# A change to a kernel

A Trainium2 kernel in Tile. Each change is traced through the code before it is run; then its result is given, and at the end why.

## The inputs

From the reference program:

~~~python
D_MODEL = 1024
BATCH = 1
SEQ = 512
DEPTH = 2
GRID_W = 64
CTX_LEN = 256
NORM_EPS = 1e-6
RW_HEADS = 6
RW_HEAD_DIM = 64
RW_WIDTH = RW_HEADS * RW_HEAD_DIM
DECAY_LORA = 64
ICLR_LORA = 64
GATE_LORA = 128
RW_LN_EPS = 64e-5
MLA_HEADS = 6
Q_LORA = 384
KV_LORA = 256
NOPE_DIM = 64
ROPE_DIM = 32
V_DIM = 64
QK_DIM = NOPE_DIM + ROPE_DIM
MLA_WIDTH = MLA_HEADS * V_DIM
ROPE_BASE = 10000.0
Q_BLOCK = 128
FT_GROUPS = 4
FT_GROUP_DIM = 64
FT_WIDTH = FT_GROUPS * FT_GROUP_DIM
D_FF = 2816
N_BRANCH = 3
N_MOD = 6
RW_COLS = 3 * RW_WIDTH + 2 * DECAY_LORA + 2 * ICLR_LORA + GATE_LORA
RW_SPLITS = (RW_WIDTH, 2 * RW_WIDTH, 3 * RW_WIDTH,
             3 * RW_WIDTH + DECAY_LORA, 3 * RW_WIDTH + 2 * DECAY_LORA,
             3 * RW_WIDTH + 2 * DECAY_LORA + ICLR_LORA, 3 * RW_WIDTH + 2 * DECAY_LORA + 2 * ICLR_LORA)
MLA_COLS = Q_LORA + KV_LORA + ROPE_DIM
IN_COLS = RW_COLS + MLA_COLS + FT_WIDTH + N_BRANCH * D_MODEL
kernel_name = 'hybrid_rwkv7_mla_fnet_dit'
~~~

The reference program's inputs, by name, type and shape:

~~~text
x: float32 [1, 512, 1024]
c: float32 [1, 1024]
ctx: float32 [1, 256, 1024]
c_ctx: float32 [1024]
w_ada: float32 [2, 1024, 6144]
b_ada: float32 [2, 6144]
g_norm1: float32 [2, 1024]
g_norm2: float32 [2, 1024]
w_in: float32 [2, 1024, 5536]
rw_conv: float32 [2, 3, 1536]
rw_w0: float32 [2, 2, 384]
rw_w_up: float32 [2, 2, 64, 384]
rw_a0: float32 [2, 2, 384]
rw_a_up: float32 [2, 2, 64, 384]
rw_g_up: float32 [2, 128, 384]
rw_k_k: float32 [2, 384]
rw_k_a: float32 [2, 384]
rw_r_k: float32 [2, 6, 64]
rw_ln_w: float32 [2, 384]
rw_ln_b: float32 [2, 384]
mla_q_norm: float32 [2, 384]
w_uq: float32 [2, 384, 576]
mla_kv_norm: float32 [2, 256]
w_ukv: float32 [2, 256, 768]
q_gain: float32 [2, 96]
k_gain: float32 [2, 96]
w_branch_a: float32 [2, 384, 1024]
w_branch_b: float32 [2, 384, 1024]
w_branch_c: float32 [2, 256, 1024]
w_out: float32 [2, 1024, 1024]
ffn_conv: float32 [2, 3, 5632]
w_up: float32 [2, 1024, 5632]
w_down: float32 [2, 2816, 1024]
~~~

## The kernel

This version passes the check below. Parts that the changes do not touch are left out, as marked.

~~~python
from contextlib import ExitStack
import math
import numpy as np
import concourse.bass as bass
import concourse.tile as tile
from concourse import mybir
from concourse._compat import with_exitstack
F32 = mybir.dt.float32
F32R = mybir.dt.float32r
I32 = mybir.dt.int32
AF = mybir.ActivationFunctionType
ALU = mybir.AluOpType
AX = mybir.AxisListType
DEPTH = 2
D = 1024
LAT, CTX = 512, 256
T = LAT + CTX
KD = D // 128
RW_W = 384
RW_T = 12
NF = 22
HEADS = 6
QK = 96
CH = 64
SEG = 256
S_LAT = (0, LAT)
S_CTX = (LAT, T)
FGROUPS = ((0, 6), (6, 12), (12, 17), (17, 22))
PCOLS = (("b_ada", 48), ("g1", 8), ("g2", 8), ("cw", 36), ("w0", 6), ("a0", 6), ("kk", 3), ("ka", 3),
         ("rk", 3), ("lnw", 3), ("lnb", 3), ("qn", 3), ("kvn", 2), ("fw", 132))
POFF = {}
NPRM = 0
# ... lines 33 to 35 left out
CCOLS = (("ident", 128), ("ones", 128), ("blk", 128), ("hsel", 2), ("sel", 2), ("mask", 256), ("m8", 32),
         ("m16", 32), ("m32", 32), ("i32", 32), ("seq", 384), ("cos", 128),
         ("sin", 128), ("cs64", 256))
COFF = {}
NCST = 0
# ... lines 41 to 43 left out
DECAY_C = math.exp(-0.5)
RMS_EPS = 1e-6
WR_BUFS = 3
DEEP = 3
NP = (4, 6)
ADA0 = (14, 16)
ADAN = (2, 2)
ADA = [(l, j, hf) for l in range(2) for j in range(6) for hf in range(2)][4:]
ADAS = (ADA[:14], ADA[14:])
ADAF = ()
LEFT = (99, 0)
TAGF, TAGO = ("r", "r"), ("s", "r")
ROF = True
MFILL, AFILL = 2.5, 0.3
FIRST = (50, 1.0)
FILL = (0.7, 0.7)
PRE = 12.0
CUTS = dict(
# ... lines 62 to 66 left out
SCHED = dict(schedule_with_timeline_sim=True)
@with_exitstack
def hybrid_backbone_kernel(ctx: ExitStack, tc: tile.TileContext, A, out, dbg=None):
    nc = tc.nc
    V, S, P, TE = nc.vector, nc.scalar, nc.gpsimd, nc.tensor
    dbg = dbg or {}
    const = ctx.enter_context(tc.tile_pool(name="const", bufs=1))
    wpool = ctx.enter_context(tc.tile_pool(name="wpool", bufs=2))
    small = ctx.enter_context(tc.tile_pool(name="small", bufs=2))
    dram = ctx.enter_context(tc.tile_pool(name="dram", bufs=1, space=bass.MemoryType.DRAM))
    banks = {}
    def psum_phase(l, name):
        if banks:
            banks.pop("es").close()
            banks.clear()
        banks["es"] = ExitStack()
        for tag, bufs in CUTS[name]:
            banks[tag] = banks["es"].enter_context(tc.tile_pool(name=f"ps_{name}{l}_{tag}", bufs=bufs, space=bass.MemoryType.PSUM, reuse_waits="tile"))
    def psmm():
        return banks["mm"].tile([128, 1024], F32, tag="mm", name="mm")
    def pss(tag="s"):
        return banks[tag].tile([128, 512], F32, tag=tag, name=tag)
    psum_phase(0, "dense")
    cst = const.tile([128, NCST], F32, name="cst")
    nc.sync.dma_start(out=cst, in_=A["cst"])
    def C(name, n=None):
        o = COFF[name]
        w = dict(CCOLS)[name] if n is None else n
        return cst[:, o:o + w]
    ident, ones128, blk, hsel = C("ident"), C("ones"), C("blk"), C("hsel")
    prm = []
    for l in range(DEPTH):
        t = const.tile([128, NPRM], F32, name=f"prm{l}")
        nc.sync.dma_start(out=t, in_=A["prm"][l])
        prm.append(t)
    def Pm(l, name, i=0, n=1):
        o = POFF[name] + i
        return prm[l][:, o:o + n]
    gains = []
    for l in range(DEPTH):
        t = const.tile([128, 2, 32], F32, name=f"gain{l}")
        nc.sync.dma_start(out=t, in_=A["gains"][l][:, 64:96].partition_broadcast(128))
        gains.append(t)
    mod = [const.tile([128, 6, 8, 2], F32, name=f"mod{l}") for l in range(DEPTH)]
    gsc = [const.tile([128, 2, 8, 2], F32, name=f"gsc{l}") for l in range(DEPTH)]
    half = [const.tile([128, 12], F32, name=f"half{l}") for l in range(DEPTH)]
    kab = [const.tile([128, 6], F32, name=f"kab{l}") for l in range(DEPTH)]
# ... lines 114 to 117 left out
    ccol = const.tile([128, 8, 2], F32, name="ccol")
    nhalf = const.tile([128, 1], F32, name="nhalf")
    P.memset(nhalf, -0.5)
    cs32 = const.tile([128, 8, 32], F32, name="cs32")
# ... lines 122 to 127 left out
    t_dram = dram.tile([3, 8, 128, T], F32, name="t_dram")
    ya_dram = dram.tile([2, 3, 128, T], F32, name="ya_dram")
    yc_dram = dram.tile([2, 2, 128, T], F32, name="yc_dram")
    x_dram = dram.tile([8, 128, T], F32, name="x_dram")
    m_dram = dram.tile([8, 128, T], F32, name="m_dram")
    rws = dram.tile([12, 128, 2, 3, 64], F32, name="rws")
    rwx = dram.tile([2, 12, 128, 3, 3, 64], F32, name="rwx")
    v_tok = dram.tile([T, 2, 3, 64], F32, name="v_tok")
    y_dram = dram.tile([2, 3, 128, T], F32, name="y_dram")
    bv_dram = dram.tile([3, 128, T], F32, name="bv_dram")
    g_dram = dram.tile([3, 128, T], F32, name="g_dram")
    def rsqrt(v, n):
        i = small.tile([128, n], I32, tag="rsi", name="rsi", padded_shape=[128, 36])
        y = small.tile([128, n], F32, tag="rsy", name="rsy", padded_shape=[128, 36])
        t = small.tile([128, n], F32, tag="rst", name="rst", padded_shape=[128, 36])
        V.tensor_scalar(out=i, in0=v.bitcast(I32), scalar1=1, scalar2=None, op0=ALU.logical_shift_right)
        V.tensor_scalar(out=y.bitcast(I32), in0=i, scalar1=-1.0, scalar2=float(0x5f3759df), op0=ALU.mult, op1=ALU.add)
        for _ in range(3):
            V.tensor_tensor(out=t, in0=y, in1=y, op=ALU.mult)
            V.scalar_tensor_tensor(out=t, in0=v, scalar=-0.5, in1=t, op0=ALU.mult, op1=ALU.mult)
            V.scalar_tensor_tensor(out=y, in0=t, scalar=1.5, in1=y, op0=ALU.add, op1=ALU.mult)
        return y
    def split(raw, H, L):
        S.activation(out=H, in_=raw, func=AF.Copy)
        V.tensor_tensor(out=L, in0=raw, in1=H.bitcast(F32), op=ALU.subtract)
    def load_w(src, kt, pool=None):
        pool, r = (wpool, WR_BUFS) if pool is None else (pool, 2)
        raw = pool.tile([128, 8, 128], F32, tag="wr", name="wr", bufs=r)[:, :kt, :]
        H = pool.tile([128, 8, 128], F32R, tag="wh", name="wh", bufs=2)[:, :kt, :]
        L = pool.tile([128, 8, 128], F32R, tag="wl", name="wl", bufs=2)[:, :kt, :]
        nc.sync.dma_start(out=raw, in_=src)
        split(raw, H, L)
        return H, L
    def dense(src, kt, XH, XL, streams, order="pass"):
        return products([load_w(src, kt)], kt, XH, XL, [streams], order)[0]
    def products(Ws, kt, XH, XL, groups, order="pass"):
        out = [psmm() for _ in Ws]
        for streams in groups:
# ... lines 166 to 169 left out
            for ps, (WH, WL) in zip(out, Ws):
                three = ((WH, XH), (WL, XH), (WH, XL))
                for n, k, (a, b) in steps:
                    W, X = three[n]
                    TE.matmul(ps[:, a:b], lhsT=W[:, k, :], rhs=X[k][:, a:b], start=(k == 0 and n == 0), stop=(k == kt - 1 and n == 2))
        return out
    def span(streams):
        return min(a for a, _ in streams), max(b for _, b in streams)
    def conv(ps, w, streams, o):
        a, b = span(streams)
        S.activation(out=o[:, a:b], in_=ps[:, a:b], func=AF.Identity, scale=w[1])
        for a, b in streams:
            V.scalar_tensor_tensor(out=o[:, a + 1:b], in0=ps[:, a:b - 1], scalar=w[0], in1=o[:, a + 1:b], op0=ALU.mult, op1=ALU.add)
            V.scalar_tensor_tensor(out=o[:, a:b - 1], in0=ps[:, a + 1:b], scalar=w[2], in1=o[:, a:b - 1], op0=ALU.mult, op1=ALU.add)
    def ada_part(l, j, hf, tag="s", pool=None):
        def buf():
            if pool is None:
                w = wpool.tile([128, 8, 128], F32, tag="wr", name="wr", bufs=WR_BUFS)
            else:
                w = pool.tile([128, 8, 128], F32, tag="wa", name="wa", bufs=8)
            return w.rearrange("p a b -> p (a b)").rearrange("p (k n) -> p k n", n=512)
        ps = pss(tag)
# ... lines 192 to 200 left out
        ps = pss(tag)
# ... lines 202 to 210 left out
    def pool_on(es, name, side, bufs=1):
        return es.enter_context(tc.tile_pool(name=name, bufs=bufs, side=("left", "right")[side], reuse_waits="tile"))
    def near(es, l, name, bufs=1):
        return pool_on(es, name, l % 2, bufs)
    def far(es, l, name, bufs=1):
        return pool_on(es, name, 1 - l % 2, bufs)
    class Norm:
        def __init__(self, l, which, xs, hH, hL, pool):
            self.l, self.which, self.xs, self.h, self.pool = l, which, xs, (hH, hL), pool
            self.xg = [pool.tile([128, T], F32, tag=f"xg{k}", name=f"xg{k}", bufs=1) for k in range(KD)]
        def gain(self, src, k, a, b):
            s = 0 if a < LAT else 1
            S.activation(out=self.xg[k][:, a:b], in_=src[k][:, a:b], func=AF.Copy, scale=gsc[self.l][:, self.which, k, s:s + 1])
        def squares(self, a, b):
            acc = self.pool.tile([128, 512], F32, tag="nacc", name="nacc", bufs=2)[:, 0:b - a]
            for k in range(KD):
                if k == 0:
                    S.activation(out=acc, in_=self.xs[k][:, a:b], func=AF.Square)
                else:
                    sq = self.pool.tile([128, 512], F32, tag="nsq", name="nsq", bufs=2)[:, 0:b - a]
                    S.activation(out=sq, in_=self.xs[k][:, a:b], func=AF.Square)
                    V.tensor_tensor(out=acc, in0=acc, in1=sq, op=ALU.add)
            return acc
        def rstd(self, accs):
# ... lines 235 to 240 left out
            v = small.tile([128, 8], F32, tag="nv", name="nv")
# ... lines 242 to 244 left out
            for acc in accs:
                rb = pss()
                for t in range(acc.shape[1] // 128):
                    dg = small.tile([128, 128], F32, tag="diag", name="diag", bufs=2)
                    V.tensor_scalar(out=dg, in0=ident, scalar1=y[:, n:n + 1], scalar2=None, op0=ALU.mult)
                    TE.matmul(rb[:, t * 128:(t + 1) * 128], lhsT=ones128, rhs=dg, start=True, stop=True)
                    n += 1
                out.append(rb[:, 0:acc.shape[1]])
            return out
        def shift(self, k, a, b):
            s = 0 if a < LAT else 1
            S.activation(out=self.h[0][k][:, a:b], in_=self.xg[k][:, a:b], func=AF.Identity, bias=self.m(k, s))
        def low(self, k, a, b):
            s = 0 if a < LAT else 1
            V.scalar_tensor_tensor(out=self.h[1][k][:, a:b], in0=self.xg[k][:, a:b], scalar=self.m(k, s),
                                   in1=self.h[0][k][:, a:b].bitcast(F32), op0=ALU.add, op1=ALU.subtract)
        def m(self, k, s):
            return mod[self.l][:, 3 * self.which, k, s:s + 1]
        def part(self, a, b):
            acc = self.squares(a, b)
            for k in range(KD):
                self.gain(self.xs, k, a, b)
            rb, = self.rstd([acc])
            for k in range(KD):
                V.tensor_tensor(out=self.xg[k][:, a:b], in0=self.xg[k][:, a:b], in1=rb, op=ALU.mult)
                self.shift(k, a, b)
            for k in range(KD):
                self.low(k, a, b)
        def before_gain(self, parts):
            for (a, b), rb in zip(parts, self.rstd([self.squares(a, b) for a, b in parts])):
                for k in range(KD):
                    V.tensor_tensor(out=self.xs[k][:, a:b], in0=self.xs[k][:, a:b], in1=rb, op=ALU.mult)
        def after_gain(self, parts):
            for a, b in parts:
                s = 0 if a < LAT else 1
                for k in range(KD):
                    g = gsc[self.l][:, self.which, k, s:s + 1]
                    S.activation(out=self.h[0][k][:, a:b], in_=self.xs[k][:, a:b], func=AF.Identity, scale=g, bias=self.m(k, s))
                    V.tensor_scalar(out=self.xg[k][:, a:b], in0=self.xs[k][:, a:b], scalar1=g, scalar2=None, op0=ALU.mult)
                    self.low(k, a, b)
    def mla(l, last, others, load_y, fill):
        q_tiles = range(4) if last else range(6)
        with ExitStack() as e1, ExitStack() as e2:
            keep = near(e1, l, "mla_keep")
            work = near(e2, l, "mla_work")
            qT = keep.tile([QK, HEADS, len(q_tiles) * 128], F32, name="qT")
            kT = keep.tile([QK, HEADS, T], F32, name="kT")
            Vn = keep.tile([128, 6, 384], F32, name="Vn")
            def load_big(src, kt, n):
                H = work.tile([128, 1728], F32R, tag="mh", name="mh")[:, :kt * n].rearrange("p (k n) -> p k n", n=n)
                L = work.tile([128, 1728], F32R, tag="ml", name="ml")[:, :kt * n].rearrange("p (k n) -> p k n", n=n)
                st = 1024 // n
                for k in range(0, kt, st):
                    e = min(kt, k + st)
                    r = wpool.tile([128, 8, 128], F32, tag="wr", name="wr", bufs=WR_BUFS).rearrange("p a b -> p (a b)")[:, :(e - k) * n]
                    r = r.rearrange("p (k n) -> p k n", n=n)
                    nc.sync.dma_start(out=r, in_=src[:, k:e])
                    split(r, H[:, k:e], L[:, k:e])
                return H, L
            def proj(ps, t, XH, XL, WH, WL, kt, lo, hi, o):
                for k in range(kt):
                    for n, (X, W) in enumerate(((XH, WH), (XL, WH), (XH, WL))):
                        TE.matmul(ps[:, o:o + hi - lo], lhsT=X(k)[:, t * 128:(t + 1) * 128], rhs=W[:, k, lo:hi],
                                  start=(k == 0 and n == 0), stop=(k == kt - 1 and n == 2))
            def latent(o, kt, n, gname):
                w = n * 128
                cH = work.tile([128, 3, T], F32R, tag="cH", name="cH")
                cL = work.tile([128, 3, T], F32R, tag="cL", name="cL")
                ps = pss()
                for j in range(kt):
                    raw = work.tile([128, T], F32, tag="raw", name="raw", bufs=2)
                    nc.sync.dma_start(out=raw[:, 0:w], in_=m_dram[o + j][:, 0:w])
                    sq = work.tile([128, T], F32, tag=f"sq{j}", name=f"sq{j}")
                    S.activation(out=sq[:, 0:w], in_=raw[:, 0:w], func=AF.Square)
                    S.activation(out=cH[:, j, 0:w], in_=raw[:, 0:w], func=AF.Identity, scale=Pm(l, gname, j))
                    V.scalar_tensor_tensor(out=cL[:, j, 0:w], in0=raw[:, 0:w], scalar=Pm(l, gname, j), in1=cH[:, j, 0:w].bitcast(F32),
                                           op0=ALU.mult, op1=ALU.subtract)
                    if j > 0:
                        V.tensor_tensor(out=sq[:, 0:w], in0=sq[:, 0:w], in1=sq_[:, 0:w], op=ALU.add)
                    sq_ = sq
                for t in range(n):
                    TE.matmul(ps[:, t:t + 1], lhsT=sq_[:, t * 128:(t + 1) * 128], rhs=ones128[:, 0:1], start=True, stop=True)
                v = small.tile([128, 8], F32, tag="nv", name="nv")
                V.tensor_scalar(out=v[:, 0:n], in0=ps[:, 0:n], scalar1=1.0 / (128 * kt), scalar2=RMS_EPS, op0=ALU.mult, op1=ALU.add)
                y = rsqrt(v[:, 0:n], n)
                yc = small.tile([128, 8], F32, tag="yc", name="yc")
                V.tensor_copy(yc[:, 0:n], y)
                return (lambda k: cH[:, k, :]), (lambda k: cL[:, k, :]), yc
            gT = keep.tile([QK, 2], F32, name="gT")
            P.memset(gT, 1.0)
            nc.sync.dma_start(out=gT[0:64], in_=A["gains"][l].rearrange("g d -> d g")[0:64])
            tab = work.tile([128, 2, 2, 4, 32], F32, name="tab")
# ... lines 337 to 344 left out
            def rotate(x, n, cos, sin):
                sw = work.tile([128, HEADS, 32], F32, tag="sw", name="sw", bufs=2)[:, 0:n]
                for a in range(2):
                    o = slice(16 * a, 16 * a + 16)
                    V.tensor_tensor(out=halves(sw[:, :, o]), in0=halves(x[:, :, o])[:, :, ::-1, :],
                                    in1=halves(sin[:, :, o]).to_broadcast([128, n, 2, 8]), op=ALU.mult)
                V.tensor_tensor(out=x, in0=x, in1=cos.to_broadcast([128, n, 32]), op=ALU.mult)
                V.tensor_tensor(out=x, in0=x, in1=sw, op=ALU.add)
            def heads_out(t, f, gi, dst):
                for h0 in (0, 4):
                    h1 = min(HEADS, h0 + 4)
                    ps = pss()
                    for h in range(h0, h1):
                        TE.transpose(ps[0:QK, (h - h0) * 128:(h - h0 + 1) * 128], f[:, h, :], ident)
                    S.activation(out=dst[:, h0:h1, t * 128:(t + 1) * 128],
                                 in_=ps[0:QK, 0:(h1 - h0) * 128].rearrange("p (h t) -> p h t", t=128), func=AF.Copy, scale=gT[:, gi:gi + 1])
            kr = work.tile([128, 6, 32], F32, name="kr")
            ks = work.tile([128, 6, 1], F32, name="ks")
            raw = work.tile([128, T], F32, tag="raw", name="raw", bufs=2)
# ... lines 364 to 369 left out
            jk = work.tile([128, 576], F32, tag="jq", name="jk", bufs=2)[:, 0:192].rearrange("p (t c) -> p t c", t=6)
# ... lines 371 to 375 left out
            WH, WL = load_big(A["w_ukv"][l], 2, 768)
            kn = work.tile([128, 6, 384], F32, tag="kn", name="kn")
            hs = work.tile([128, 6, 6], F32, name="hs")
            for t in range(6):
# ... lines 380 to 382 left out
                jk = work.tile([128, 576], F32, tag="jq", name="jk", bufs=2)[:, 0:384]
# ... lines 384 to 392 left out
            for t in range(6):
                f = work.tile([128, HEADS, QK], F32, tag="f", name="f", bufs=2)
# ... lines 395 to 402 left out
            WH, WL = load_big(A["w_uq"][l], 3, 576)
            for t in q_tiles:
# ... lines 405 to 407 left out
                f = work.tile([128, HEADS, QK], F32, tag="f", name="f", bufs=2)
                jq = work.tile([128, HEADS, QK], F32, tag="jq", name="jq", bufs=2)
                pv = ps.rearrange("p (a c) -> p a c", a=2)[:, :, 0:288]
                S.activation(out=jq.rearrange("p (a h) d -> p a (h d)", a=2), in_=pv, func=AF.Square, scale=yc[:, t:t + 1])
                hq = small.tile([128, 6], F32, tag="hq", name="hq")
# ... lines 413 to 415 left out
                V.tensor_scalar(out=y, in0=y, scalar1=yc[:, t:t + 1], scalar2=None, op0=ALU.mult)
                yb = y.rearrange("p (a h) -> p a h", a=2).unsqueeze(3).to_broadcast([128, 2, 3, QK])
                V.tensor_tensor(out=f.rearrange("p (a h) d -> p a h d", a=2), in0=pv.rearrange("p a (h d) -> p a h d", d=QK), in1=yb, op=ALU.mult)
                if t < 4:
                    rotate(f[:, :, 64:96], HEADS, tab[:, 0, 0, t:t + 1], tab[:, 0, 1, t:t + 1])
                else:
                    V.tensor_tensor(out=f[:, :, 64:96], in0=f[:, :, 64:96], in1=gains[l][:, 0:1].to_broadcast([128, HEADS, 32]), op=ALU.mult)
                heads_out(t, f, 0, qT)
                fill()
            if others is not None:
                others()
            e2.close()
            yX = load_y()
            yBH, yBL = yX[1]
            work = near(e1, l, "mla_att")
            sc = QK ** -0.5
            for hp in range(3):
                for t in q_tiles:
# ... lines 434 to 436 left out
                    for p in range(2):
# ... lines 438 to 442 left out
                        mx = small.tile([128, 4], F32, tag="mx", name="mx", bufs=4)
                        V.tensor_reduce(out=mx[:, 0:1], in_=ps[:, k0:T], op=ALU.max, axis=AX.X)
                        V.tensor_scalar(out=mx[:, 1:2], in0=mx[:, 0:1], scalar1=-sc, scalar2=None, op0=ALU.mult)
                        pr = work.tile([128, T], F32, tag="pr", name="pr", bufs=2)
# ... lines 447 to 452 left out
                        pt = work.tile([128, T], F32, tag="pt", name="pt", bufs=4)
                        for e, (j0, j1) in enumerate(((0, 4), (4, 6))):
                            if j1 * 128 <= k0:
                                continue
                            pp = pss()
                            for j in range(j0, j1):
                                TE.transpose(pp[:, (j - j0) * 128:(j - j0 + 1) * 128], pr[:, j * 128:(j + 1) * 128], ident)
                            if e == 0:
                                S.activation(out=pt[:, j0 * 128:j1 * 128], in_=pp[:, 0:(j1 - j0) * 128], func=AF.Copy)
                            else:
                                V.tensor_copy(pt[:, j0 * 128:j1 * 128], pp[:, 0:(j1 - j0) * 128])
                        pts.append(pt)
                        fill(AFILL)
                    po = pss()
                    for j in kts:
                        for p in range(2):
                            h = 2 * hp + p
                            TE.matmul(po[64 * p:64 * p + 64, 0:128], lhsT=Vn[:, j, h * 64:(h + 1) * 64],
                                      rhs=pts[p][:, j * 128:(j + 1) * 128], start=(j == kts[0]), stop=(j == 5))
                    o = slice(t * 128, (t + 1) * 128)
                    S.activation(out=yBH[hp][:, o], in_=po[:, 0:128], func=AF.Copy)
                    V.tensor_tensor(out=yBL[hp][:, o], in0=po[:, 0:128], in1=yBH[hp][:, o].bitcast(F32), op=ALU.subtract)
        return yX
    def fourier(l, last, pool, dst, fill):
        streams = (S_LAT,) if last else (S_LAT, S_CTX)
# ... lines 478 to 480 left out
        for i in range(2):
            f = pool.tile([128, nt * 128], F32, name=f"fT{i}")
            nc.sync.dma_start(out=f, in_=m_dram[i][:, a0:b0])
            fT.append(f)
        mats = []
        for (a, b), name in zip(streams, ("dft_l", "dft_c")):
            m = pool.tile([128, 2, (b - a) // 128, b - a], F32, name=name)
            nc.sync.dma_start(out=m, in_=A[name])
            mats.append(m)
        z = pool.tile([128, nt, 512], F32, name="z")
        for t in range(nt):
            ps = pss(TAGF[l])
            for i in range(2):
                TE.matmul(ps[:, i * 256:(i + 1) * 256], lhsT=fT[i][:, t * 128:(t + 1) * 128], rhs=C("cs64"), start=True, stop=True)
            S.activation(out=z[:, t], in_=ps, func=AF.Copy)
            fill()
        for i in range(2):
            H, L = (pool.tile([128, nt * 128], F32R, tag=f"yC{q}", name=f"yC{q}", bufs=1) for q in range(2))
            for (a, b), m in zip(streams, mats):
                ps = pss(TAGF[l])[:, 0:b - a]
                n = (b - a) // 128
                for q in range(2):
                    for t in range(n):
                        TE.matmul(ps, lhsT=z[:, a // 128 + t, i * 256 + q * 128:i * 256 + (q + 1) * 128], rhs=m[:, q, t, :],
# ... lines 505 to 509 left out
    def gate_part(it, W, hH, hL, streams, pool):
        a0, b0 = span(streams)
        t = pool.tile([128, T], F32, tag="gt", name="gt")
        for a, b in streams:
            ps = pss("w")[:, 0:b - a]
            if it == ("m", 7):
                for n in range(4):
# ... lines 517 to 520 left out
            else:
                WH, WL = W
# ... lines 523 to 531 left out
    class Background:
        def __init__(self, l, items, hH, hL, streams, pool):
            self.l, self.items, self.h, self.streams, self.pool = l, list(items), (hH, hL), streams, pool
            self.due, self.gen, self.W, self.wp, self.slots = 0.0, None, {}, None, 0
        def weights(self, it):
            if it not in self.W:
                if it[0] == "g":
                    self.W[it] = load_w(A["w_g"][self.l, it[1] * 8 + it[2]], 8, self.wp)
                elif it[1] == 7:
                    raw = (self.wp or wpool).tile([128, 8, 128], F32, tag="wr", name="wr", bufs=2 if self.wp else WR_BUFS)
                    self.W[it] = raw.rearrange("p a b -> p (a b)")[:, 0:256].rearrange("p (k n) -> p k n", n=32)
                    nc.sync.dma_start(out=self.W[it], in_=A["w_kr"][self.l])
                else:
                    self.W[it] = load_w(A["w_m"][self.l, it[1]], 8, self.wp)
        def start(self, ahead=True):
            it = self.items.pop(0)
            if it[0] == "a":
                return ada_part(it[1], it[2], it[3], "w")
            self.weights(it)
            if ahead and self.items and self.items[0][0] != "a":
                self.weights(self.items[0])
            both = it[0] == "m" and it[1] > 4
            return gate_part(it, self.W.pop(it), *self.h, (S_LAT, S_CTX) if both else self.streams, self.pool)
        def take(self, n, pool):
            self.wp = pool
            for i in range(n):
                for _ in self.start(i < n - 1):
                    pass
            self.wp = None
        def run(self, us):
            self.due += us
            while self.due > 0:
                if self.gen is None:
                    if not self.items:
                        return
                    self.gen = self.start()
                n = next(self.gen, None)
                if n is None:
                    self.gen = None
                else:
                    self.due -= n
        def after(self, ins):
            self.slots += 1
            with tc.high_priority(), tc.issue_after(ins.ins):
                self.run(FIRST[1] if self.slots <= FIRST[0] else FILL[self.l])
        def drain(self, items=0):
            while len(self.items) > items:
                self.run(1.0)
            while self.gen is not None:
                if next(self.gen, None) is None:
                    self.gen = None
            self.due = 0.0
    def head_rstd(sq, a, b, scale, eps, pool, tag="s"):
        t0, t1 = a // 128, b // 128
        n = 2 * (t1 - t0)
        ps = pss(tag)
        for t in range(t0, t1):
            TE.matmul(ps[:, 2 * (t - t0):2 * (t - t0) + 2], lhsT=sq[:, t * 128:(t + 1) * 128], rhs=hsel, start=True, stop=True)
        v = small.tile([128, 12], F32, tag="hv", name="hv")
        V.tensor_scalar(out=v[:, 0:n], in0=ps[:, 0:n], scalar1=scale, scalar2=eps, op0=ALU.mult, op1=ALU.add)
        y = rsqrt(v[:, 0:n], n)
        rex = pool.tile([128, 12, 64], F32, tag="tmp2", name="rex", bufs=2)
# ... lines 594 to 603 left out
    def rwkv_project(l, last, W2, hH, hL, pool):
        both = (S_LAT, S_CTX)
        ystreams = (S_LAT,) if last else both
        ya, yb = span(ystreams)
        yo = (slice(None), slice(ya, yb))
        def taps(i):
            return [Pm(l, "cw", tap * RW_T + i) for tap in range(3)]
        def rwcol(i, streams, o):
            conv(dense(A["w_rw"][l, i], 8, hH, hL, streams), taps(i), streams, o)
        def tmp(name, bufs=1):
            return pool.tile([128, T], F32, tag=name, name=name, bufs=bufs)
        up = pool.tile([128, 3, RW_W], F32, name="up")
        nc.sync.dma_start(out=up, in_=A["lora"][l])
        wd, ad, sg = tmp("wd"), tmp("ad"), tmp("sg")
        for i, ps, o in zip((9, 10), products(W2, 8, hH, hL, [(r,) for r in both]), (wd, ad)):
# ... lines 619 to 624 left out
        def put(d, w, ct, t):
            P.dma_start(out=rwx[d, :, :, w, ct, :].rearrange("c p t -> p c t"), in_=c3(t))
        vn = pool.tile([128, 6, 2, 3, 64], F32, name="vn")
        def column(i, name, bufs, streams=both):
            o = tmp(name, bufs)
            rwcol(i, streams, o)
            return o
# ... lines 632 to 641 left out
            def lora(j, src, outs):
                for a, b in both:
                    pp = [pss(), pss()]
                    for d in range(2):
                        pd = slice(64 * d, 64 * d + 64)
                        TE.matmul(pp[d][:, 0:b - a], lhsT=up[pd, j, cs_], rhs=src[pd, a:b], start=True, stop=True)
                    for d in range(2):
                        i = 6 * j + 3 * d + ct
                        S.activation(out=outs[d][:, a:b], in_=pp[d][:, 0:b - a], func=AF.Tanh, scale=0.5, bias=half[l][:, i:i + 1])
# ... lines 651 to 673 left out
        def values(ct, v):
            for w0 in (0, 4):
                w1 = min(6, w0 + 4)
                ps = pss()
                for w in range(w0, w1):
                    TE.transpose(ps[:, (w - w0) * 128:(w - w0 + 1) * 128], v[:, w * 128:(w + 1) * 128], ident)
                S.activation(out=vn[:, w0:w1, :, ct, :], in_=ps[:, 0:(w1 - w0) * 128].rearrange("p (w q i) -> p w q i", q=2, i=64), func=AF.Copy)
# ... lines 681 to 710 left out
    def rwkv_scan(l, last, pool, fill):
        hs = (slice(0, 64), slice(64, 128))
        mask = C("mask").rearrange("p (d t) -> p d t", d=2)
        NS = mybir.DependencyInfo(mybir.DependencyClass.NoSync, mybir.DependencyReason.DATA)
        TTs = [pool.tile([128, 6, 64], F32, name=f"TT{i}") for i in range(DEEP)]
        Gs = [pool.tile([128, 400], F32, name=f"G{i}") for i in range(2)]
# ... lines 717 to 720 left out
        S0 = pool.tile([128, 6, 64], F32, tag="St", name="St", bufs=2)
        P.memset(S0, 0.0)
        def chunks(n):
            return (8 + n, 11 - n) if n < 4 else (n - 4, 11 - n)
        def load(n):
            ch = chunks(n)
            need_y = not (last and n < 4)
            X = pool.tile([128, 5, 2, 192], F32, tag="X", name="X", bufs=2)
            UV = pool.tile([128, 2, 6, 64], F32, tag="UV", name="UV", bufs=3)
            for d in range(2):
                w = 2 if need_y else 1
                nc.sync.dma_start(out=X[:, 2:5, d], in_=rwx[d, ch[d]].rearrange("p w c t -> p w (c t)"))
                nc.sync.dma_start(out=X[:, 0:w, d], in_=rws[ch[d], :, 0:w].rearrange("p w c t -> p w (c t)"))
                for p in range(2):
                    nc.sync.dma_start(out=UV[hs[1 - p], p, 3 * d:3 * d + 3, :], in_=v_tok[ch[d] * 64:ch[d] * 64 + 64, p])
            return X, UV
        def prep(n, X, UV):
            need_y = not (last and n < 4)
            w = 128 if need_y else 64
            cum = pool.tile([128, 2, 192], F32, tag="cum", name="cum", bufs=1)
            V.tensor_tensor_scan(out=cum.rearrange("p d x -> p (d x)"), data0=C("seq"), data1=X[:, 4].rearrange("p d x -> p (d x)"),
                                 initial=0.0, op0=ALU.mult, op1=ALU.add)
            G = Gs[n % 2]
            I = pool.tile([128, 2, 192], F32, tag="I", name="I", bufs=1)
            gc = pool.tile([128, 6], F32, tag="gc", name="gc", bufs=4)
# ... lines 746 to 755 left out
            AR = pool.tile([128, 6, 128], F32, tag="AR", name="AR", bufs=DEEP)
            BK = pool.tile([128, 6, 192], F32, tag="BK", name="BK", bufs=1)
# ... lines 758 to 764 left out
            MA = pool.tile([128, 2, 6, 64], F32, tag="MA", name="MA", bufs=2)
            MY = pool.tile([128, 2, 6, 64], F32, tag="MY", name="MY", bufs=DEEP)
            for d in range(2):
                pp = [pss("f")[:, 0:384].rearrange("p (u t) -> p u t", t=128) for _ in range(2)]
                for ct in range(3):
                    u = 3 * d + ct
                    for p in range(2):
                        i = TE.matmul(pp[p][:, ct, 0:w], lhsT=BK[hs[p], u, 64 * p:64 * p + 128], rhs=AR[hs[p], u, 0:w], start=True, stop=True)
                fill(i)
# ... lines 774 to 777 left out
            Bn = pool.tile([128, 2, 6, 64], F32, tag="Bn", name="Bn", bufs=DEEP)
            pp = [pss("f"), pss("f")]
            for u in range(6):
                for p in range(2):
                    i = TE.transpose(pp[p][:, u * 64:(u + 1) * 64], BK[hs[p], u, 64 * p:64 * p + 128], ident[hs[p], hs[p]])
            fill(i)
            for p in range(2):
                S.activation(out=Bn[:, p].rearrange("p u j -> p (u j)"), in_=pp[p][:, 0:384], func=AF.Copy)
            ps = pss("f")
            for u in range(6):
                for p in range(2):
                    o = hs[1 - p]
                    i = TE.matmul(ps[hs[p], u * 64:(u + 1) * 64], lhsT=MA[o, p, u, :], rhs=UV[o, p, u, :], start=True, stop=True)
            fill(i)
            AV = pool.tile([128, 384], F32, tag="AV", name="AV", bufs=DEEP)
            S.activation(out=AV, in_=ps[:, 0:384], func=AF.Copy)
            TT = inverse(n, MA)
            return AR, MY, Bn, TT, gc, AV
        def inverse(n, M):
            def sm(name, w=32):
                return pool.tile([128, 6, w], F32, tag="i" + name, name="i" + name, bufs=2)
            def msk(name):
                return C(name).unsqueeze(1).to_broadcast([128, 6, 32])
            def quads(lhs, rhs, w=32):
                ps = pss(f"i{n % 2}")
                pv = ps[:, 0:6 * w].rearrange("p (c t) -> p c t", t=w)
                for u in range(6):
                    for q in range(4):
                        qq = slice(32 * q, 32 * q + 32)
                        i = TE.matmul(pv[qq, u, :], lhsT=lhs[qq, u, :], rhs=rhs[qq, u, :], start=True, stop=True)
                fill(i)
                return pv
            def sl(p, b):
                return slice(64 * p + 32 * b, 64 * p + 32 * b + 32)
            F = sm("F")
# ... lines 813 to 837 left out
            TT = TTs[n % DEEP]
            for p in range(2):
                for b in range(2):
                    S.activation(out=TT[sl(p, b), :, 32 * b:32 * b + 32], in_=X[sl(p, b)], func=AF.Copy)
            ps = pss(f"i{n % 2}")
            for u in range(6):
                ct, (b0, b1) = u % 3, ((0, 1), (1, 0))[u // 3]
# ... lines 845 to 863 left out
        def step(n, S0, UV, pk):
# ... lines 865 to 872 left out
            Rh = pool.tile([128, 384], F32, tag="Rh", name="Rh", bufs=1)
            V.tensor_tensor(out=Rh, in0=ps[:, 0:384], in1=AV, op=ALU.add)
            ps = pss("st")
            for u in range(6):
                for p in range(2):
                    i = TE.matmul(ps[hs[p], u * 64:(u + 1) * 64], lhsT=TT[hs[p], u, :], rhs=Rh[hs[p], u * 64:(u + 1) * 64], start=True, stop=True)
            fill(i)
            pv = ps[:, 0:384].rearrange("p (u i) -> p u i", i=64)
            V.tensor_copy(UV[hs[0], 0], pv[hs[0]])
            S.activation(out=UV[hs[1], 1], in_=pv[hs[1]], func=AF.Copy)
            S1 = None
            if n < 11:
                gb = gc.unsqueeze(2).to_broadcast([128, 6, 64])
                Sg = pool.tile([128, 6, 64], F32, tag="Sg", name="Sg", bufs=1)
                P.tensor_tensor(out=Sg, in0=S0, in1=gb, op=ALU.mult)
                ps = pss("st")
                for u in range(6):
                    for p in range(2):
                        i = TE.matmul(ps[hs[p], u * 64:(u + 1) * 64], lhsT=Bn[:, p, u, :], rhs=UV[:, p, u, :], start=True, stop=True)
                fill(i)
                S1 = pool.tile([128, 6, 64], F32, tag="St", name="St", bufs=2)
                V.tensor_tensor(out=S1, in0=ps[:, 0:384].rearrange("p (u i) -> p u i", i=64), in1=gb, op=ALU.mult)
                V.tensor_tensor(out=S1, in0=S1, in1=Sg, op=ALU.add)
            if need_y:
                ps = pss("st")
                prev = [None, None]
                for u in range(6):
                    for p in range(2):
                        o = ps[hs[p], u * 64:(u + 1) * 64]
                        m1 = TE.matmul(o, lhsT=S0[hs[p], u, :], rhs=AR[hs[p], u, 64:128], start=True, stop=False)
                        if prev[p] is not None:
                            tc.add_manual_dep(m1.ins, prev[p].ins.name, NS, reason="one accumulation group at a time in a quadrant")
                        prev[p] = TE.matmul(o, lhsT=UV[:, p, u, :], rhs=MY[:, p, u, :], start=False, stop=True)
                yt = pool.tile([128, 2, 3, 64], F32, tag="yt", name="yt", bufs=2)
                S.activation(out=yt, in_=ps[:, 0:384].rearrange("p (d c t) -> p d c t", d=2, c=3), func=AF.Copy)
# ... lines 908 to 911 left out
        pk = [prep(0, *ld[0])]
        ld.append(load(2))
        pk.append(prep(1, *ld[1]))
        for n in range(12):
            S0 = step(n, S0, ld[n][1], pk[n])
            if n + 3 < 12:
                ld.append(load(n + 3))
            if n + 2 < 12:
                pk.append(prep(n + 2, *ld[n + 2]))
    def rwkv_out(l, last, pool, fill):
        ystreams = (S_LAT,) if last else (S_LAT, S_CTX)
        ya, yb = span(ystreams)
        yo = (slice(None), slice(ya, yb))
        for ct in range(3):
            def tmp(name, bufs=2):
                return pool.tile([128, T], F32, tag=name, name=name, bufs=bufs)
# ... lines 928 to 933 left out
            for a, b in ystreams:
                ps = pss(TAGO[l])
                TE.matmul(ps[:, 0:b - a], lhsT=blk, rhs=y[:, a:b], start=True, stop=True)
                V.scalar_tensor_tensor(out=y[:, a:b], in0=ps[:, 0:b - a], scalar=-1.0 / 64, in1=y[:, a:b], op0=ALU.mult, op1=ALU.add)
            S.activation(out=y1[yo], in_=y[yo], func=AF.Square)
            rb = head_rstd(y1, ya, yb, 1.0 / 64, 64e-5, pool, TAGO[l])
            for a, b, ps in rb:
                V.scalar_tensor_tensor(out=y[:, a:b], in0=ps[:, 0:b - a], scalar=Pm(l, "lnw", ct), in1=y[:, a:b], op0=ALU.mult, op1=ALU.mult)
            V.tensor_tensor(out=y[yo], in0=y[yo], in1=bv[yo], op=ALU.add)
            V.tensor_tensor(out=y[yo], in0=y[yo], in1=g[yo], op=ALU.mult)
            H, L = (pool.tile([128, T], F32R, tag=f"yA{q}", name=f"yA{q}", bufs=1) for q in range(2))
            split(y[yo], H[yo], L[yo])
            nc.sync.dma_start(out=ya_dram[0, ct][yo], in_=H[yo].bitcast(F32))
            nc.sync.dma_start(out=ya_dram[1, ct][yo], in_=L[yo].bitcast(F32))
            if f"yA{l}" in dbg:
                nc.sync.dma_start(out=dbg[f"yA{l}"][ct][yo], in_=y[yo])
            fill()
    def residual(x, ps, parts, l, j, c):
        for a, b in parts:
            s = 0 if a < LAT else 1
            V.scalar_tensor_tensor(out=x[:, a:b], in0=ps[:, a:b], scalar=mod[l][:, j, c, s:s + 1], in1=x[:, a:b], op0=ALU.mult, op1=ALU.add)
# ... lines 955 to 957 left out
    for k in range(KD):
        x = xp.tile([128, T], F32, name=f"x{k}")
        nc.sync.dma_start(out=x, in_=A["xT"][k])
        xs.append(x)
    def heads_w(l):
        return [load_w(A["w_rw"][l, i], 8) for i in (9, 10)]
    hst = ExitStack()
    hp_ = near(hst, 0, "h0")
    hH = [hp_.tile([128, T], F32R, name=f"hH{k}") for k in range(KD)]
    hL = [hp_.tile([128, T], F32R, name=f"hL{k}") for k in range(KD)]
# ... lines 968 to 978 left out
    for l in range(DEPTH):
        last = l == DEPTH - 1
        both = (S_LAT, S_CTX)
        streams = (S_LAT,) if last else both
# ... lines 983 to 987 left out
        with ExitStack():
            gp = far(yst, l, f"gt{l}")
            items = [("m", i) for i in (5, 6, 7, 2, 3, 4, 0, 1)] + [("g", x, c) for c in range(8) for x in range(3)]
            adas = list(ADAS[l])
            mixed = []
            for i, it in enumerate(items):
                mixed.append(it)
                if i >= ADA0[l] and (i - ADA0[l]) % ADAN[l] == 0 and adas:
                    mixed.append(("a",) + adas.pop(0))
# ... lines 997 to 1008 left out
            def load_y():
                yp = far(yst, l, f"y{l}")
                yX = [[[yp.tile([128, T], F32R, name=f"y{x}{q}{i}") for i in range(kt)] for q in range(2)] for x, kt in enumerate((3, 3, 2))]
                for x, src in ((2, yc_dram), (0, ya_dram)):
                    for q in range(2):
                        for i in range(len(yX[x][q])):
                            P.dma_start(out=yX[x][q][i][:, ar], in_=src[q, i][:, ar])
                return yX
            def fill(us=MFILL):
                bg.run(us)
            side = far if last else near
            def others():
                with ExitStack() as e2:
                    if ROF and not last:
                        rwkv_out(l, last, side(e2, l, f"ro{l}"), fill)
                    fourier(l, last, side(e2, l, f"ft{l}"), yc_dram, fill)
                    if last:
                        e2.close()
                    if last or not ROF:
                        rwkv_out(l, last, side(e2, l, f"ro{l}"), fill)
# ... lines 1029 to 1041 left out
        with ExitStack() as es:
            for c in range(8):
                x = xp.tile([128, T], F32, name=f"x{c}")
                xs.append(x)
            ap_ = near(es, l, f"ma{l}")
            mH = [ap_.tile([128, T], F32R, name=f"mH{k}") for k in range(KD)]
            mL = [ap_.tile([128, T], F32R, name=f"mL{k}") for k in range(KD)]
            with ExitStack() as e2:
                tp = near(e2, l, f"mt{l}")
                for c in range(8):
                    acc = None
                    for x in (2, 1, 0):
                        t = tp.tile([128, T], F32, tag=f"t{x}", name=f"t{x}", bufs=2)
# ... lines 1055 to 1067 left out
            hH = [hp_.tile([128, T], F32R, name=f"fH{k}") for k in range(KD)]
            hL = [hp_.tile([128, T], F32R, name=f"fL{k}") for k in range(KD)]
# ... lines 1070 to 1079 left out
        with ExitStack() as es:
            fp = near(es, l, f"ff{l}", 2)
            for gi, (f0, f1) in enumerate(FGROUPS):
                gH, gL = [], []
                for f in range(f0, f1):
                    ab = []
                    groups = [(r,) for r in parts] if f < 1 else [streams]
                    for i, ps in zip((f, NF + f), products([load_w(A["w_up"][l, i], 8) for i in (f, NF + f)], 8, hH, hL, groups)):
                        o = fp.tile([128, T], F32, tag=f"ab{i // NF}", name=f"ab{i // NF}")
# ... lines 1089 to 1092 left out
                    h = fp.tile([128, T], F32R, tag=f"gH{f - f0}", name=f"gH{f - f0}", bufs=1)
                    lo = fp.tile([128, T], F32R, tag=f"gL{f - f0}", name=f"gL{f - f0}", bufs=1)
# ... lines 1095 to 1101 left out
                if end:
                    fst.close()
                    if not last:
                        hst = ExitStack()
                        hp_ = near(hst, l + 1, f"h{l + 1}")
                        hH = [hp_.tile([128, T], F32R, name=f"hH{k}") for k in range(KD)]
                        hL = [hp_.tile([128, T], F32R, name=f"hL{k}") for k in range(KD)]
# ... lines 1109 to 1125 left out
def _constants():
# ... lines 1127 to 1157 left out
    cst = np.concatenate([c[n].astype(f).reshape(128, w) for n, w in CCOLS], 1)
    def dft(L):
        a = 2 * np.pi * ((np.arange(L)[:, None] * np.arange(L)[None, :]) % L) / L
        sc = 1.0 / math.sqrt(L * 64)
        m = np.stack([np.cos(a) * sc, -np.sin(a) * sc]).astype(f)
        return np.ascontiguousarray(m.reshape(2, L // 128, 128, L).transpose(2, 0, 1, 3))
    return cst, dft(LAT), dft(CTX)
def _layout(I):
    g = {k: np.asarray(v) for k, v in I.items()}
    A = {}
# ... lines 1168 to 1174 left out
    def cols(w, n):
        L, K, N = w.shape
        return w.reshape(L, K // 128, 128, N // n, n).transpose(0, 3, 2, 1, 4)
    def whole(w):
        L, K, N = w.shape
        return w.reshape(L, K // 128, 128, N).transpose(0, 2, 1, 3)
# ... lines 1181 to 1196 left out
def kernel(**inputs):
# ... lines 1198 to 1201 left out
    for name, a in _layout(inputs).items():
        arrays[f"in_{name}"] = a
        aps[name] = nc.dram_tensor(f"in_{name}", a.shape, mybir.dt.from_np(a.dtype), kind="ExternalInput").ap()
    o = nc.dram_tensor("out_0", (KD, 128, LAT), F32, kind="ExternalOutput").ap()
# ... lines 1206 to 1211 left out
~~~

## The check

Each version is built for the chip and then run in the instruction-level simulator with its race detector on. The run must end, and the outputs must be finite and agree with the reference within bounds. A version can fail by a data race, a semaphore race, a deadlock, NaN or inf, wrong values, a read of memory that it has not written, or a refusal by the build. The simulator fills memory that was never written with NaN and refuses most reads of bytes that still belong to an earlier tile. Tile gives a tile its slot at its first write; tiles of one tag take their slots in the order in which the code first writes them, while other ready work may be reordered; a deadlock over slots is found when the kernel is built.

## Change 1, to the kernel above

~~~diff
--- before.py
+++ after.py
@@ -49,14 +49,15 @@
 ADA0 = (14, 16)
 ADAN = (2, 2)
 ADA = [(l, j, hf) for l in range(2) for j in range(6) for hf in range(2)][4:]
-ADAS = (ADA[:14], ADA[14:])
+ADAS = (ADA[:12], ADA[12:])
 ADAF = ()
 LEFT = (99, 0)
 TAGF, TAGO = ("r", "r"), ("s", "r")
 ROF = True
 MFILL, AFILL = 2.5, 0.3
-FIRST = (50, 1.0)
-FILL = (0.7, 0.7)
+FIRST = (40, 1.3)
+MORE = False
+FILL = (0.9, 0.9)
 PRE = 12.0
 CUTS = dict(
     dense=(("mm", 2), ("s", 3), ("w", 1)),
@@ -287,12 +288,13 @@
         with ExitStack() as e1, ExitStack() as e2:
             keep = near(e1, l, "mla_keep")
             work = near(e2, l, "mla_work")
+            nb = 2 if last else 1
             qT = keep.tile([QK, HEADS, len(q_tiles) * 128], F32, name="qT")
             kT = keep.tile([QK, HEADS, T], F32, name="kT")
             Vn = keep.tile([128, 6, 384], F32, name="Vn")
             def load_big(src, kt, n):
-                H = work.tile([128, 1728], F32R, tag="mh", name="mh")[:, :kt * n].rearrange("p (k n) -> p k n", n=n)
-                L = work.tile([128, 1728], F32R, tag="ml", name="ml")[:, :kt * n].rearrange("p (k n) -> p k n", n=n)
+                H = work.tile([128, 1728], F32R, tag="mh", name="mh", bufs=nb)[:, :kt * n].rearrange("p (k n) -> p k n", n=n)
+                L = work.tile([128, 1728], F32R, tag="ml", name="ml", bufs=nb)[:, :kt * n].rearrange("p (k n) -> p k n", n=n)
                 st = 1024 // n
                 for k in range(0, kt, st):
                     e = min(kt, k + st)
@@ -308,8 +310,8 @@
                                   start=(k == 0 and n == 0), stop=(k == kt - 1 and n == 2))
             def latent(o, kt, n, gname):
                 w = n * 128
-                cH = work.tile([128, 3, T], F32R, tag="cH", name="cH")
-                cL = work.tile([128, 3, T], F32R, tag="cL", name="cL")
+                cH = work.tile([128, 3, T], F32R, tag="cH", name="cH", bufs=nb)
+                cL = work.tile([128, 3, T], F32R, tag="cL", name="cL", bufs=nb)
                 ps = pss()
                 for j in range(kt):
                     raw = work.tile([128, T], F32, tag="raw", name="raw", bufs=2)
@@ -463,7 +465,7 @@
                                 V.tensor_copy(pt[:, j0 * 128:j1 * 128], pp[:, 0:(j1 - j0) * 128])
                         pts.append(pt)
                         fill(AFILL)
-                    po = pss()
+                    po = pss("r")
                     for j in kts:
                         for p in range(2):
                             h = 2 * hp + p
@@ -770,7 +772,8 @@
                     u = 3 * d + ct
                     for p in range(2):
                         i = TE.matmul(pp[p][:, ct, 0:w], lhsT=BK[hs[p], u, 64 * p:64 * p + 128], rhs=AR[hs[p], u, 0:w], start=True, stop=True)
-                fill(i)
+                if MORE:
+                    fill(i)
                 for i, M in ((0, MA), (1, MY))[:w // 64]:
                     mb = mask[:, d, 64 * i:64 * i + 64].unsqueeze(1).to_broadcast([128, 3, 64])
                     for p in range(2):
@@ -780,7 +783,8 @@
             for u in range(6):
                 for p in range(2):
                     i = TE.transpose(pp[p][:, u * 64:(u + 1) * 64], BK[hs[p], u, 64 * p:64 * p + 128], ident[hs[p], hs[p]])
-            fill(i)
+            if MORE:
+                fill(i)
             for p in range(2):
                 S.activation(out=Bn[:, p].rearrange("p u j -> p (u j)"), in_=pp[p][:, 0:384], func=AF.Copy)
             ps = pss("f")
@@ -788,7 +792,8 @@
                 for p in range(2):
                     o = hs[1 - p]
                     i = TE.matmul(ps[hs[p], u * 64:(u + 1) * 64], lhsT=MA[o, p, u, :], rhs=UV[o, p, u, :], start=True, stop=True)
-            fill(i)
+            if MORE:
+                fill(i)
             AV = pool.tile([128, 384], F32, tag="AV", name="AV", bufs=DEEP)
             S.activation(out=AV, in_=ps[:, 0:384], func=AF.Copy)
             TT = inverse(n, MA)
~~~

### Trace

1. Hunks in order.
 - `ADAS` split moves from 14/6 to 12/8. It touches which layer's background computes which `mod` halves.
 - `FIRST` becomes (40, 1.3), `FILL` becomes (0.9, 0.9), and `MORE = False` is new.
 - `nb = 2 if last else 1` sets the slots of tags "mh", "ml", "cH", "cL" in `mla_work`.
 - `po = pss()` becomes `pss("r")`: another PSUM tag for the attention output.
 - Three sites of `fill(i)` in `prep` are put behind `if MORE`; the first sits in a loop of two, so four calls per chunk go.

2. ADA split. The full list has 2·6·2 = 24 entries, and `[4:]` leaves 20: layer 0 has j = 2..5 (8 entries), layer 1 has j = 0..5 (12). Before, layer 0's background held its own 8 plus layer 1's j = 0, 1, 2. Now it holds its own 8 plus layer 1's j = 0, 1. Layer 1 gets j = 2..5, 8 entries.
 Does anything read layer 1's j = 2 before layer 1's background writes it? `m` reads `mod[self.l][:, 3 * self.which, k, s:s + 1]`, so j = 0 and j = 3. The first norm of layer 1 needs j = 0 directly, and j = 1 if the scale index follows the usual order; both stay in layer 0. `residual` reads `mod[l][:, j, c, s:s + 1]` with j from the caller. The caller is not printed; a gate at j = 2 would be applied after the branches of layer 1 are mixed.

3. Are all 8 entries of layer 1 placed? `mixed` walks 8 + 24 = 32 items and inserts at `i >= ADA0[l] and (i - ADA0[l]) % ADAN[l] == 0`. For l = 1 those are i = 16, 18, ..., 30: exactly 8 places. First trip: i = 16 takes (1, 2, 0). Middle: i = 22 takes (1, 3, 1). Last: i = 30 takes (1, 5, 1), ahead of item 31, the last gate item. The list empties exactly.
 For l = 0 the places are i = 14, ..., 30: 9. The old 14 left five over and the new 12 leaves three, so a remainder existed already and is smaller now. Its handling is among lines 997 to 1008, left out. The l = 0 entries come first, so all eight sit inside the nine places.

4. Budget. `after` runs `FIRST[1] if self.slots <= FIRST[0] else FILL[self.l]`. The first slots give 40·1.3 = 52 against 50·1.0 = 50, and later ones 0.9 against 0.7. Four calls per chunk are gone, 48 over twelve.
 Could the "m" items be unfinished when `latent` reads `m_dram`? They are the first eight of `items` and no ada item comes before i = 14, so they get the first 52 units. `take` and `drain` also run items, and `LEFT = (99, 0)` suggests a full drain for layer 1, but the call lies in lines left out. Taken over the first slots alone, 52 against 50, the early budget is not lower. Unfinished later items stay in `items` and are taken by the mla `fill` calls or a drain.

5. Do the removed fills take ordering with them? `after` opens `tc.issue_after(ins.ins)`, which only queues background work behind an instruction; it orders nothing of the scan itself. After the removed call in the d loop, `for i, M in ((0, MA), (1, MY))` rebinds `i`, and `i` is bound anew before each later `fill`. With `MORE` defined at module level, no name is missing. After the removed calls, a generator left suspended resumes at the next `fill` in `inverse` or `step`, so the "w" bank and "wr" slots held by it are still released.

6. `pss("r")`. `banks[tag]` must hold "r" in the phase of mla. `CUTS` lines are partly left out. `TAGF = ("r", "r")` makes `fourier` call `pss(TAGF[l])`, and `rwkv_out` uses "r" in layer 1; `others` is written to be called inside `mla` with no phase change between. So "r" exists where `others` runs, and mla can run in that same phase. The tile is [128, 512] F32, one bank, the same shape as "s".
 Writes: for p = 0, 1 into `po[64 * p:64 * p + 64, 0:128]`, `start=(j == kts[0])`, `stop=(j == 5)`. The two groups lie in quadrants 0–1 and 2–3. The Trainium skill's PSUM page says zero regions are per bank and 32-partition quadrant, so one group's start leaves the other's bits alone. Readers are S then V into `yBH`/`yBL`; Tile orders a same-bank pair of engines.
 With one "r" slot, would there be a wait for ever? Tile t = 0's `po` is released by the S and V reads, which depend only on the matmuls and `yX`. The next `po` waits for those and they wait for nothing later. `fill(AFILL)` uses "w", not "r". No cycle follows.

7. Rotation with nb = 2. `latent` is called for kv and q; `load_big` for `w_ukv` (2·768 = 1536 ≤ 1728) and `w_uq` (3·576 = 1728). In layer 1 the second call now gets its own slot instead of waiting for the first's readers. Each view is written by `split`, or by the Identity activation and the subtract, before `proj` reads it: columns 0:w of kt rows are written and read. In `cH` for q in layer 1, w = 512 and t stays below 4. Among the tiles of one tag, more slots remove waits and add none. Layer 0 keeps one slot.

8. Space. Growth in layer 1 is 2·6912 + 2·9216 = 32256 bytes per partition. Visible `mla_work` was mh/ml 13824, cH/cL 18432, raw 6144, sq 9216, tab 2048, sw 1536, kr/ks/hs about 936, jq 4608, kn 9216, f 4608: about 70.6 KB, now about 102.8 KB. `mla_keep` is 12288 + 18432 + 9216, about 39.9 KB. `wpool` is 28672; const and small are roughly 14 KB.
 Sum about 185.5 KB, plus `gt` 3 KB: about 188.5 KB against about 208 KiB. This fits only if the h tiles (49152) are closed by then.
 If `fourier` opens its 32768 bytes while `mla_work` is open, the sum is about 221 KB, which is over. Layer 0 with `others` nested would already exceed the limit, so there it cannot be nested. Whether layer 1 passes `others` into `mla` is decided in lines 1029 to 1041, and when h closes in lines 997 to 1008, both left out. The total at the peak cannot be formed; this stays the open risk.

9. Weighing. The ada split fills its places exactly, the fills carry no ordering, the extra slots are written before they are read, and the "r" bank closes its accumulation per quadrant. The riskiest new access is `po = pss("r")`; `TAGF, TAGO = ("r", "r"), ("s", "r")` together with the S and V reads closes it. The one fault that may be met first is a refusal for space in layer 1, possible but not shown by printed lines. The forecast is a pass, with that refusal as the main alternative.

Verdict before the run: it passes the check (chance of passing: 60 in 100).

### Result

The version was refused by the build.

~~~text
ValueError: Not enough space for pool "ft1" with 32 kb per partition, max_allocated=0 in MemoryType.SB. There was 23.625 kb per partition left
  Pool allocated at kernel.py:213
  line 1212, in kernel: hybrid_backbone_kernel(tc, aps, o)
~~~

## Trying a fix

Step 8 named this space risk: "ft1" is `fourier`'s 32768 bytes, requested while layer 1's `mla_work` is open. 23.625 KB remain, so 8.375 KB are missing. Second slots cost 13.5 KB for "mh"/"ml", 18 KB for "cH"/"cL". Dropping the latter leaves more room for the later "ro1" pool.

~~~diff
--- before.py
+++ after.py
@@ -311,6 +311,6 @@
             def latent(o, kt, n, gname):
                 w = n * 128
-                cH = work.tile([128, 3, T], F32R, tag="cH", name="cH", bufs=nb)
-                cL = work.tile([128, 3, T], F32R, tag="cL", name="cL", bufs=nb)
+                cH = work.tile([128, 3, T], F32R, tag="cH", name="cH")
+                cL = work.tile([128, 3, T], F32R, tag="cL", name="cL")
                 ps = pss()
                 for j in range(kt):
~~~

Free space at "ft1" becomes 23.625 + 18 = 41.625 KB against 32 KB. "ro1" likely needs about 27 KB, from one doubled row tag and three single ones, "tmp2" and "yA0"/"yA1", and that also fits, though its left-out tags could add more. The single "cH"/"cL" slot is the order that passed before. The remaining risk is a fault the refusal hid, in the ada split, the changed fills or the "r" bank; a pass is likelier. Chance of passing: 83 in 100.

The patched version passed the check.

The run confirms that single "cH" and "cL" slots make room for "ft1", and that "ro1" also fits; the patched version was not run on a chip. The patch removes the overflow itself and gives up the doubled latent slots, while "mh" and "ml" keep theirs. The forecast's 27 KB for "ro1", with its one doubled row tag, rests in part on left-out lines; the pass does not prove it.

## Why change 1 failed

Pools that are open together must fit the partition together; the rule comes from the message. `mla` calls `others()` before `e2.close()`, so `mla_work` still holds its room when the callback's pools open. The lines that pass `others` in layer 1 are left out, but the patch only shrinks `mla_work` and "ft1" then fits, so the two are open together. With one slot for each of the four tags that the change doubled, 55.125 KB would have been left at that point, and this margin protected the kernel before the change.

On a chip. The build refuses this version, so no program exists and nothing reaches a chip.

The trace in hindsight. Step 8 found the fault and then let it go. Its sum of about 188.5 KB leaves about 24 KB, close to what the build reported, and it called the total with `fourier` open "over". It then said "The total at the peak cannot be formed", and step 9 ranked the refusal below a pass.

The remark that layer 0 "cannot be nested" says nothing of layer 1, where the h tiles can be gone and `qT` is smaller. Printed lines pointed to nesting: `others()` stands before `e2.close()` inside `mla`, and `side = far if last else near` sends layer 1's pools to the side opposite `mla_work`. Step 6 itself took `others` as "written to be called inside `mla`".

Steps 2 to 7 concern matters that neither result contradicts, and the patched version passes with their hunks in place, apart from the second "cH" and "cL" slots of step 7, which it takes back. The second pool inside `others`, that of `rwkv_out`, was not added up in the trace. In layer 1 it opens only after the inner `e2.close()` has closed "ft1", so it needs its own sum with `mla_work`, without "ft1".

To carry over. When a change adds slots to a pool, add up, at each point before that pool's close, all the pools that are open together there, including those opened by a callback such as `others()`, and let an overflow in such a sum outweigh a pass.
